# A change to a kernel

A Trainium2 kernel in raw Bass. Each change is traced through the code before it is run; then its result is given, and at the end why.

## The inputs

From the reference program:

~~~python
D_MODEL = 2048
BATCH = 1
SEQ = 256
DEPTH = 1
CHUNK = 64
N_MIXERS = 3
HEAD_DIM = 64
ROPE_THETA = 10000.0
MAX_START_FRAME = 4096
RMS_EPS = 1e-6
SUBLN_EPS = 1e-5
MASK_VALUE = -1e30
SWA_WINDOW = 128
SWA_WINDOW_CHUNKS = SWA_WINDOW // CHUNK
SWA_Q_HEADS = D_MODEL // HEAD_DIM
SWA_KV_HEADS = 8
SWA_GROUP = SWA_Q_HEADS // SWA_KV_HEADS
DIFF_HEADS = D_MODEL // (2 * HEAD_DIM)
DIFF_Q_BLOCK = 128
RWKV_HEAD = 64
RWKV_HEADS = D_MODEL // RWKV_HEAD
RWKV_DECAY_LORA = 96
RWKV_AAA_LORA = 96
RWKV_GATE_LORA = 256
RWKV_LNX_EPS = 64e-5
FFN_HIDDEN = ((8 * D_MODEL // 3 + 255) // 256) * 256
N_SWA_LAYERS = (DEPTH + N_MIXERS - 1) // N_MIXERS
N_DIFF_LAYERS = (DEPTH + N_MIXERS - 2) // N_MIXERS
N_RWKV_LAYERS = DEPTH // N_MIXERS
kernel_name = "hybrid_swa_diff_rwkv7_adaln_sandwich"
~~~

The reference program's inputs, by name, type and shape:

~~~text
x: float32 [1, 256, 2048]
c: float32 [1, 2048]
positions: int32 [1, 256]
mod_w: float32 [1, 2048, 12288]
mod_b: float32 [1, 12288]
norm_g: float32 [1, 4, 2048]
ffn_w_in: float32 [1, 2048, 11264]
ffn_w_out: float32 [1, 5632, 2048]
swa_w_qkv: float32 [1, 2048, 3072]
swa_w_o: float32 [1, 2048, 2048]
swa_sinks: float32 [1, 32]
diff_w_qkv: float32 [0, 2048, 6144]
diff_w_o: float32 [0, 2048, 2048]
diff_lambda: float32 [0, 4, 64]
diff_subln_g: float32 [0, 128]
rwkv_mu: float32 [0, 6, 2048]
rwkv_w_rkv: float32 [0, 3, 2048, 2048]
rwkv_w_o: float32 [0, 2048, 2048]
rwkv_w0: float32 [0, 2048]
rwkv_w1: float32 [0, 2048, 96]
rwkv_w2: float32 [0, 96, 2048]
rwkv_a0: float32 [0, 2048]
rwkv_a1: float32 [0, 2048, 96]
rwkv_a2: float32 [0, 96, 2048]
rwkv_g1: float32 [0, 2048, 256]
rwkv_g2: float32 [0, 256, 2048]
rwkv_k_k: float32 [0, 2048]
rwkv_k_a: float32 [0, 2048]
rwkv_r_k: float32 [0, 32, 64]
rwkv_lnx_g: float32 [0, 2048]
rwkv_lnx_b: float32 [0, 2048]
~~~

## The kernel

This version passes the check below. Parts that the changes do not touch are left out, as marked.

~~~python
from contextlib import ExitStack
import concourse.bass as bass
from concourse import mybir
P = 128
F32 = mybir.dt.float32
F32R = mybir.dt.float32r
I32 = mybir.dt.int32
ACT = mybir.ActivationFunctionType
ALU = mybir.AluOpType
AX = mybir.AxisListType
D = 2048
T = 256
HB = T // P
KT = D // P
N = 512
NB = D // N
HD = 64
HALF = HD // 2
CHUNK = 64
QH = D // HD
# ... lines 21 to 23 left out
FB = F // N
# ... lines 25 to 30 left out
MHALF = D // 2
# ... lines 32 to 38 left out
PI_IN = 3.1415925
TWO_PI = (6.28125, 0.0019350051879882812, 3.0199188e-07)
# ... lines 41 to 47 stand in the diff
        def sem(name):
            return ctx.enter_context(nc.semaphore(name))
# ... lines 50 to 56 left out
        cb = sb("cb", [P, D])
# ... lines 58 to 66 left out
        ones = sb("ones", [P, P])
        gcol = sb("gcol", [P, 4, KT])
        mbias = sb("mbias", [P, 6 * KT])
        modT = sb("modT", [P, 6 * KT])
        acol = sb("acol", [P, KT])
        vcol = sb("vcol", [P, KT])
# ... lines 73 to 86 left out
        def at(name, kb, shape, dt=F32):
            return nc.alloc_sbuf_tensor_at(name, shape, dt, offset=base + int(kb * 1024))
# ... lines 89 to 91 left out
        posf = at("posf", 73, [P, HB])
        freq = at("freq", 73.5, [P, HALF])
        ccol = at("ccol", 64, [P, KT])
        ccz = at("ccz", 78, [P, KT, 32])
        gacc = at("gacc", 67, [P, 2, N])
        graw = [at(f"graw{s}", 8 * s, [P, GP * N])[:, :] for s in range(GRING)]
        oThi = at("oThi", 0, [P, KT, T], F32R)
        oTlo = at("oTlo", 16, [P, KT, T], F32R)
        qs = at("qs", 32, [P, HB, N])
        qs0 = at("qs0", 70, [P, HB, N])
        q1a, q1b, q1c = (at(f"q1{e}", kb, [P, HB, N]) for e, kb in (("a", 74), ("b", 32), ("c", 36)))
        qr = at("qr", 36, [P, HB, N])
# ... lines 104 to 109 stand in the diff
        vS = at("vS", 60, [P, KVW])
        pS = at("pS", 62, [P, 2, 2, 4, P])
        pT = at("pT", 70, [P, 2, 2, N])
        whi_g = at("whi_g", 0, [P, WP, N], F32R)
        wlo_g = at("wlo_g", 16, [P, WP, N], F32R)
        whi_in = at("whi_in", 0, [P, 2, WP, N], F32R)
        wlo_in = at("wlo_in", 16, [P, 2, WP, N], F32R)
# ... lines 117 to 123 stand in the diff
        guT = at("guT", 0, [P, FT, T])
        diag3 = at("diag3", 44, [P, 8, P])
        sg = at("sg", 72, [P, HB, N])
        gu = at("gu", 76, [P, HB, N])
        ps = ctx.enter_context(nc.psum_tensor("ps", [P, 8, N], F32))
# ... lines 129 to 131 left out
        w_loaded = [sem(f"w_loaded{s}") for s in range(WRING)]
        hi_done, lo_half, lo_done = sem("hi_done"), sem("lo_half"), sem("lo_done")
        pe_done = sem("pe_done")
        m_loaded = [sem(f"m_loaded{s}") for s in range(MRING)]
        g_loaded = [sem(f"g_loaded{s}") for s in range(GRING)]
        gate_loaded = [sem(f"gate_loaded{s}") for s in range(2)]
        late_loaded = [sem(f"late_loaded{s}") for s in range(4)]
        acc_step = sem("acc_step")
        cz_zero, g_step, g_evac, reduced, mod_added = (
            sem(n) for n in ("cz_zero", "g_step", "g_evac", "reduced", "mod_added"))
        cb_in, g_in, gain_in, cb_pe = sem("cb_in"), sem("g_in"), sem("gain_in"), sem("cb_pe")
        c_in, k_in, x_in, x1_in = sem("c_in"), sem("k_in"), sem("x_in"), sem("x1_in")
        consts = sem("consts")
        id_zero, id_done = sem("id_zero"), sem("id_done")
        silu_c = sem("silu_c")
        setup = sem("setup")
        sines = sem("sines")
        tables = sem("tables")
        xsq, xms, xrs, xn, xt, nT_done = (sem(n) for n in ("xsq", "xms", "xrs", "xn", "xt", "nT_done"))
        a1, hf_done, hhi_done, h_ready = (sem(n) for n in ("a1", "hf_done", "hhi_done", "h_ready"))
        half_done, half_evac = sem("half_done"), sem("half_evac")
        q1_pe, q1_evac, q1_add, q1_sum = sem("q1_pe"), sem("q1_evac"), sem("q1_add"), sem("q1_sum")
        rope_a, rope_b, rope_c = sem("rope_a"), sem("rope_b"), sem("rope_c")
        zeros, v_shift = sem("zeros"), sem("v_shift")
        qk_pe, qT_done, kT_done = sem("qk_pe"), sem("qT_done"), sem("kT_done")
        sc_pe, rmax, m_ready, es_sum, es_done = (
            sem(n) for n in ("sc_pe", "rmax", "m_ready", "es_sum", "es_done"))
        p_exp, den_sum, r_ready, p_act = (
# ... lines 160 to 165 stand in the diff
        hf2, hhi2, h2_ready, a2 = (sem(n) for n in ("hf2", "hhi2", "h2_ready", "a2"))
        nq_done, f3_done, h3_hi, h3_ready = sem("nq_done"), sem("f3_done"), sem("h3_hi"), sem("h3_ready")
        f_half, silu_done, gu_done, gu_pe, guT_done = (
            sem(n) for n in ("f_half", "silu_done", "gu_done", "gu_pe", "guT_done"))
        gk_hi, gk_lo = sem("gk_hi"), sem("gk_lo")
        y2_bank, y2sq, y2sum, y2ms, y2rs, y2_step, y2_gated, y2_diag, y2_pe, y2_act, stored = (
            sem(n) for n in ("y2_bank", "y2sq", "y2sum", "y2ms", "y2rs", "y2_step", "y2_gated", "y2_diag", "y2_pe", "y2_act", "stored"))
# ... lines 173 to 176 left out
        def split_of(q, s):
# ... lines 178 to 180 left out
            if g in (36, 37):
                e = slice(8 * (g - 36), 8 * (g - 35))
                return [t[:, e].rearrange("p (w a) t -> p w (a t)", w=WP) for t in (hThi, hTlo)]
            if g == 40:
                return whi_m, wlo_m
# ... lines 186 to 191 stand in the diff
        @block.sync
        def _(sp):
            def load_w(q, s, src, first=False):
# ... lines 195 to 197 left out
                sp.dma_start(raw[:, s], src).then_inc(w_loaded[s], 16)
            def load_g(n, j):
# ... lines 200 to 202 left out
                sp.dma_start(graw[p % GRING], mod_h[n, j]).then_inc(g_loaded[p % GRING], 16)
            def load_m(n, j):
# ... lines 205 to 207 left out
                src = mod_w[bass.ds(4 * (n - 4 if isinstance(n, int) and n < 8 else n - 8) + f, 1), :,
                            half * MHALF:(half + 1) * MHALF]
                sp.dma_start(mraw[:, j % 4], src.rearrange("a p k -> p (a k)")).then_inc(m_loaded[j % 4], 16)
            def block_src(w, r, col):
                return w[bass.ds(col, 1), r].rearrange("a p t n -> p (a t) n")
            sp.dma_start(ccol[:, :], cT).then_inc(c_in, 16)
            sp.dma_start(cb[0:1, :], crow).then_inc(cb_in, 16)
            def load_first_w(g):
                load_w(g // 4, g % 4, block_src(w_qkv, g // 4, (NB, 0, NB + 1, 1)[g % 4]), first=g < 4)
            def load_block(g):
                if g < 24:
                    src = block_src(w_qkv, g % 4, g // 4 - 2)
                elif g < 40:
                    n, k = WO_ORDER[g - 24]
                    src = block_src(w_o, k, n)
                elif g < 56:
                    c, r = F_FIRST[g - 40]
                    src = block_src(w_in, r, (0, FB, 1, FB + 1)[c])
                else:
                    src = block_src(w_in, g - 56, 2)
# ... lines 228 to 330 left out
            with sp.Fori(0, FT // 4) as i:
                for s in range(4):
                    src = w_out.rearrange("(k s p) (a n) -> s p k a n", p=P, s=4, n=N)[s][:, bass.ds(i, 1)]
# ... lines 334 to 341 left out
        def _(act):
            A = nc.scalar.activation
            def hi(q, s):
# ... lines 345 to 354 left out
                A(split_of(q, s)[0], raw[:, s], ACT.Copy).then_inc(hi_done, 1)
            act.dma_start(mbias[:], modbT).then_inc(g_in, 16)
            for b in range(HB):
                act.dma_start(x0[:, b], x[b * P:(b + 1) * P, :]).then_inc(x_in, 16)
            act.dma_start(gcol[:], gT).then_inc(gain_in, 16)
            for dst, src in ((posi, pos), (freq, invf), (sinkp, sinks)):
                act.dma_start(dst[:], src).then_inc(k_in, 16)
# ... lines 362 to 371 left out
            for b in range(HB):
                act.wait_ge(xrs, b + 1)
# ... lines 374 to 383 stand in the diff
                    A(nT[:, 4 * r:4 * r + 4, b * P:(b + 1) * P],
                      ps[:, X_BANKS[4 * b + r]].rearrange("p (k t) -> p k t", t=P), ACT.Copy).then_inc(nT_done, 1)
            def half_ready(sig, count, q, b):
                if b == 0:
                    act.wait_ge(sig, count)
                else:
                    act.wait_ge(pe_done, 4 * q + 4)
            def q1_part(c, b):
# ... lines 392 to 395 left out
                A((q1a, q1b, q1c)[c][:, b], ps[:, 6 + c % 2], ACT.Copy).then_inc(q1_evac, 1)
            def kqv_out(e, b):
# ... lines 398 to 400 left out
                A((qs, qs0, vr)[e][:, b], ps[:, 2 * e + b], ACT.Copy).then_inc(half_evac, 1)
            sums_out(0)
            hi(0, 0)
            for c in range(4):
                act.wait_ge(hf_done, c + 1)
                A(hThi[:, 4 * c:4 * c + 4], nT[:, 4 * c:4 * c + 4], ACT.Copy).then_inc(hhi_done, 1)
# ... lines 407 to 460 left out
            def evac_q(i, b):
                if b == 0:
                    act.wait_ge(rope_c, i + 1)
                half_ready(half_done, i + 2, 2 + i, b)
                A(qs[:, b], ps[:, b], ACT.Copy).then_inc(half_evac, 1)
# ... lines 466 to 474 left out
            act.wait_ge(half_evac, 6)
# ... lines 476 to 489 left out
            evac_q(2, 0)
            hi_of(20)
# ... lines 492 to 497 stand in the diff
            normalise(1, 0)
            normalise(1, 1)
            hi_of(23)
            pT_out(1)
            qT_out(2)
# ... lines 503 to 508 stand in the diff
            evac_q(3, 1)
            hi_of(25)
            normalise(2, 0)
# ... lines 512 to 523 stand in the diff
                    act.wait_ge(half_evac, 10 + 2 * w + b + 1)
                    if w or b:
# ... lines 526 to 538 left out
            hi_of(30)
# ... lines 540 to 563 stand in the diff
            hi_of(39)
# ... lines 565 to 568 left out
            def squares_x1(b):
                for e in range(4):
                    cs = slice(e * N, (e + 1) * N)
# ... lines 572 to 583 left out
            def h2_hi(n):
# ... lines 585 to 590 left out
                A(hThi[:, 4 * r:4 * r + 4, b * P:(b + 1) * P],
                  hf[:, n % 2].rearrange("p (k t) -> p k t", t=P), ACT.Copy).then_inc(hhi2, 1)
# ... lines 593 to 633 left out
            A(guT[:, 0:4, 0:P], ps[:, 2].rearrange("p (k t) -> p k t", t=P), ACT.Copy).then_inc(guT_done, 1)
            hi(14, 0)
            def f1(i, tail):
                q = 10 + 2 * i
                for u in range(2):
                    for s in range(4):
# ... lines 640 to 642 left out
                        if u == 0 and s == 1:
                            act.wait_ge(gu_pe, 2 * i - 1)
                            A(guT[:, bass.ds(4 * i - 4, 4), 0:P],
                              ps[:, 6].rearrange("p (k t) -> p k t", t=P), ACT.Copy).then_inc(guT_done, 1)
                        if u == 0 and s == 3:
                            act.wait_ge(gu_done, 2 * i)
                            for b in range(HB):
# ... lines 650 to 656 stand in the diff
                    act.wait_ge(guT_done, 2 * (FB - 1))
                A(hThi[:, s], guT[:, bass.ds(4 * i + s, 1)].rearrange("p k t -> p (k t)"),
                  ACT.Copy).then_inc(gk_hi, 1)
# ... lines 660 to 663 left out
            A(guT[:, 4 * FB - 4:4 * FB, 0:P], ps[:, 6].rearrange("p (k t) -> p k t", t=P),
              ACT.Copy).then_inc(guT_done, 1)
            q2 = G_F2 // 4
            def f2(i, end=False):
                for s in range(4):
# ... lines 669 to 671 left out
                    elif not end:
# ... lines 673 to 682 left out
                  accum_out=ssq[:, n // NB, n % NB:n % NB + 1]).then_inc(y2sq, 1)
# ... lines 684 to 690 stand in the diff
                A(x1[:, b, 3 * N:], ps[:, b], ACT.Copy).then_inc(y2_act, 1)
# ... lines 692 to 700 left out
        def _(dve):
# ... lines 702 to 720 left out
            count = [0]
# ... lines 722 to 827 left out
            def max_and_sinks(i, x):
# ... lines 829 to 842 left out
                V.tensor_tensor(esink[:, x].rearrange("p u t -> p (u t)"),
                                negm[:, x].rearrange("p u t -> p (u t)"),
                                sinkp[:, 16 * i + 8 * x:16 * i + 8 * x + 8], ALU.add).then_inc(es_sum, 1)
            def denominator(i, u):
                dve.wait_ge(p_exp, 2 * i + u + 1)
                dve.wait_ge(es_done, 2 * i + u + 1)
                V.tensor_tensor(den[:, u], den[:, u], esink[:, u], ALU.add).then_inc(den_sum, 1)
                dve.wait_ge(den_sum, 2 * i + u + 1)
                V.reciprocal(den[:, u], den[:, u]).then_inc(r_ready, 1)
            def oT_lo(i):
                for x in range(2):
                    dve.wait_ge(oThi_done, 2 * i + x + 1)
                    hi4 = oThi[:, 4 * i:4 * i + 4, x * P:(x + 1) * P]
# ... lines 856 to 866 stand in the diff
                next(turned)
# ... lines 868 to 870 left out
            keys = rope_parts(0, half_evac, 2, qs, kr[:])
# ... lines 872 to 874 left out
            first_q = rope_parts(1, half_evac, 4, qs0, qr[:])
# ... lines 876 to 902 left out
            mods(42, 1)
# ... lines 904 to 910 stand in the diff
            mods(46, 1)
# ... lines 912 to 917 left out
            denominator(2, 1)
# ... lines 919 to 928 stand in the diff
            max_and_sinks(3, 1)
# ... lines 930 to 938 left out
            oT_lo(3)
# ... lines 940 to 966 stand in the diff
                V.tensor_scalar(stat[:, 6 + b:7 + b], ssq[:, b, 3:4], 1.0 / D, stat[:, 4 + b:5 + b], ALU.mult,
                                ALU.add).then_inc(yms, 1)
            def residual(b):
                dve.wait_ge(z_done, 3 + b)
                dve.wait_ge(yrs, 2 * b + 1)
                for e in range(4):
                    cs = slice(e * N, (e + 1) * N)
                    V.scalar_tensor_tensor(x1[:, b, cs], y[:, b, cs], rstd[:, b:b + 1], x1[:, b, cs], ALU.mult,
                                           ALU.add).then_inc(x1_done, 1)
# ... lines 976 to 980 left out
                V.tensor_reduce(stat[:, b:b + 1], ssq[:, b], AX.X, ALU.add).then_inc(ychain, 1)
                dve.wait_ge(ychain, 3 + b)
                V.tensor_scalar(stat[:, 8 + b:9 + b], stat[:, b:b + 1], 1.0 / D, RMS_EPS, ALU.mult,
                                ALU.add).then_inc(yms, 1)
            def norm_x1(b):
                dve.wait_ge(yrs, 2 * b + 2)
                for e in range(2 - b):
                    cs = slice(e * D // 2, (e + 1) * D // 2)
                    V.tensor_scalar(y[:, b, cs], x1[:, b, cs], rstd[:, 2 + b:3 + b], None,
                                    ALU.mult).then_inc(n2_dve, 1)
# ... lines 991 to 1011 left out
            dve.wait_ge(half_evac, 14)
            dve.wait_ge(ysq, 4)
            gate(slice(0, 2 * N), 2)
# ... lines 1015 to 1021 stand in the diff
            dve.wait_ge(ychain, 2)
            dve.wait_ge(acc_step, MPN * 10)
            V.scalar_tensor_tensor(acol[:, 0:12], modT[:, 4 * KT:4 * KT + 12], 1.0, gcol[:, 2, 0:12], ALU.add,
                                   ALU.mult).then_inc(a2, 1)
# ... lines 1026 to 1082 left out
            def f1(i, with_mod, tail):
# ... lines 1084 to 1096 left out
                for b in range(HB):
# ... lines 1098 to 1102 left out
                    V.tensor_tensor(gu[:, b], sg[:, b], ps[:, 2 + b], ALU.mult).then_inc(gu_done, 1)
            def gk_low(i, s):
                dve.wait_ge(gk_hi, 4 * i + s + 1)
                V.tensor_tensor(hTlo[:, s], guT[:, bass.ds(4 * i + s, 1)].rearrange("p k t -> p (k t)"),
                                hThi[:, s].bitcast(F32), ALU.subtract).then_inc(gk_lo, 1)
# ... lines 1108 to 1114 stand in the diff
            f1(FB - 1, False, True)
            dve.wait_ge(gu_pe, 2 * FB)
# ... lines 1117 to 1119 left out
            def f2(i, end=False):
                for s in range(4):
# ... lines 1122 to 1124 left out
                    elif not end:
# ... lines 1126 to 1131 left out
            def gated_y2(b, *es):
                for e in es:
                    dve.wait_ge(y2sq, NB * b + e + 1)
                    V.tensor_tensor(gated(b, e), ps[:, NB * b + e], grow[:, e * N:(e + 1) * N],
                                    ALU.mult).then_inc(y2_gated, 1)
            def mean_y2(b):
                dve.wait_ge(y2sq, NB * (b + 1))
                V.tensor_reduce(stat[:, 2 + b:3 + b], ssq[:, b], AX.X, ALU.add).then_inc(y2sum, 1)
                dve.wait_ge(y2sum, b + 1)
                V.tensor_scalar(stat[:, 10 + b:11 + b], stat[:, 2 + b:3 + b], 1.0 / D, RMS_EPS, ALU.mult,
                                ALU.add).then_inc(y2ms, 1)
# ... lines 1143 to 1158 left out
        def _(pool):
# ... lines 1160 to 1170 left out
            def diagonals(dst, rnd):
                G.tensor_tensor(dst[:], ident[:].unsqueeze(1).broadcast_to([P, 8, P]),
                                vcol[:, bass.ds(8 * rnd, 8)].unsqueeze(2).broadcast_to([P, 8, P]),
                                ALU.mult).then_inc(diag_done, 1)
            def load_gate(p):
                if p >= 28:
                    pool.wait_ge(pe_done, p - 4)
                    pool.dma_start(glate[p % 4], mod_h[p // GP, p % GP]).then_inc(late_loaded[p % 4], 16)
# ... lines 1179 to 1184 left out
                pool.dma_start(graw[(1, 3)[p % 2]], mod_h[p // GP, p % GP]).then_inc(gate_loaded[p % 2], 16)
# ... lines 1186 to 1196 left out
            load_gate(27)
            load_gate(28)
# ... lines 1199 to 1208 stand in the diff
                inv_root(rstd[:, dst:dst + 1], stat[:, src:src + 1], yrs)
            rstds(0)
            rstds(1)
# ... lines 1212 to 1220 stand in the diff
            pool.wait_ge(y2ms, 2)
            inv_root(rstd[:, 5:6], stat[:, 11:12], y2rs)
        @block.tensor
        def _(pe):
            mm = nc.tensor.matmul
# ... lines 1226 to 1236 left out
            def project(q, s, hT, lT, bank, half_sig, bank_free=None, slot=None, halves=(0, 1), ends=(0, 3),
                        tiles=range(WP)):
                r = s if slot is None else slot
                for b in halves:
                    if s == ends[0] and bank_free is not None:
                        pe.wait_ge(bank_free[0], bank_free[1] + b)
                    for t in tiles:
# ... lines 1244 to 1246 left out
                        last = three(ps[:, bank + b], hT[:, k, b * P:(b + 1) * P], lT[:, k, b * P:(b + 1) * P],
                                     q, r, t, s == ends[0] and t == 0, s == ends[1] and t == WP - 1)
                    if s == ends[1] and b == 0:
                        last.then_inc(half_sig, 1)
                if 1 in halves and WP - 1 in tiles:
                    last.then_inc(pe_done, 1)
            def turn(dst, src):
                return nc.tensor.transpose(dst, src, ident[:, :])
            def sums(n, js):
                for j in js:
                    p = GP * n + j
                    pe.wait_ge(g_loaded[p % GRING], 16 * (p // GRING + 1))
                    if n >= 2 and j == 0:
                        pe.wait_ge(mod_added, n - 1)
                        pe.wait_ge(q1_evac, 2 * n - 2)
                    for t in range(4):
# ... lines 1263 to 1284 stand in the diff
                    if j == 0:
                        pe.wait_ge(oT_ready, 8)
                for t in range(4):
                    last = mm(ps[32 * t:32 * t + 32, bank], ccz[:, 4 * j + t],
                              src[:, t * N:(t + 1) * N], start=j == 0, stop=j == GP - 1)
                last.then_inc(g_step, 1)
            pe.wait_ge(consts, 1)
            pe.wait_ge(cb_in, 16)
            for e in range(NB):
                mm(ps[:, e], ones[0:1, :], cb[0:1, e * N:(e + 1) * N], start=True, stop=True).then_inc(cb_pe, 1)
# ... lines 1295 to 1298 left out
            for b in range(HB):
                pe.wait_ge(xn, b + 1)
                for r in range(4):
                    if 4 * b + r >= 6:
                        pe.wait_ge(nT_done, 4 * b + r - 5)
                    for t in range(4):
                        last = turn(ps[:, X_BANKS[4 * b + r], t * P:(t + 1) * P], x0[:, b, (4 * r + t) * P:(4 * r + t + 1) * P])
                    last.then_inc(xt, 1)
                sums(0, (2 + b,))
            columns(0)
            def last_q(c, b):
# ... lines 1310 to 1313 left out
                for t in range(WP):
# ... lines 1315 to 1317 left out
                    last = three(ps[:, 6 + (b if c == 3 else c % 2)], hThi[:, k, b * P:(b + 1) * P],
# ... lines 1319 to 1336 left out
            def p_turn(i):
                for x in range(2):
                    for u in range(2):
                        pe.wait_ge(p_act, 4 * i + 2 * x + u + 1)
                        for t in range(4):
                            last = turn(ps[:, 2 + 2 * x + u, t * P:(t + 1) * P], pS[:, x, u, t])
                        last.then_inc(pt_pe, 1)
            def k_turn():
                pe.wait_ge(rope_c, 1)
                pe.wait_ge(half_evac, 4)
                for i in range(4):
                    for b in range(HB):
                        last = turn(ps[:, 2 + i // 2, (2 * (i % 2) + b) * P:(2 * (i % 2) + b + 1) * P],
# ... lines 1350 to 1352 left out
            def q_turn(i):
# ... lines 1354 to 1358 left out
                for pr in range(4):
                    for b in range(HB):
                        last = turn(ps[:, 2 + pr // 2, (2 * (pr % 2) + b) * P:(2 * (pr % 2) + b + 1) * P],
# ... lines 1362 to 1364 left out
            def scores(i):
# ... lines 1366 to 1370 left out
                for x in range(2):
                    for y2 in range(2):
                        c = 2 * x + y2
                        keys = slice(max(c - 1, 0) * CHUNK, (c + 1) * CHUNK)
                        for w in range(2):
                            for u in range(2):
                                rows = slice(u * HD, (u + 1) * HD)
                                t = 2 * y2 + w
                                last = mm(ps[:, 2 + 2 * x + u, t * P:t * P + keys.stop - keys.start],
                                          qT[rows, c, 2 * w:2 * w + 2].rearrange("p m q -> p (m q)"),
                                          kT[rows, i, keys], start=True, stop=True)
                    last.then_inc(sc_pe, 1)
            def outputs(i):
# ... lines 1384 to 1386 left out
                for x in range(2):
                    for y2 in range(2):
                        c = 2 * x + y2
                        for u in range(2):
                            cols = slice((2 * i + u) * HD, (2 * i + u + 1) * HD)
                            o = ps[u * HD:(u + 1) * HD, 4 + x].rearrange("p (m t) -> p m t", m=4)
                            v = (vr[0:CHUNK, 0, cols], vr[:, 0, cols], vS[:, cols], vr[:, 1, cols])[c]
                            rows = slice(0, CHUNK if c == 0 else P)
                            last = mm(o[:, :, y2 * CHUNK:(y2 + 1) * CHUNK], v,
                                      pT[rows, x, u, y2 * 256:(y2 + 1) * 256], start=True, stop=True)
                    last.then_inc(pv_pe, 1)
            def q_block(g, halves=(0, 1)):
                project(g // 4, g % 4, hThi, hTlo, 0, half_done, (half_evac, 1 if g < 20 else 7), halves=halves)
            def o_block(g, halves=(0, 1), ends=(0, 3), tiles=range(WP)):
                n, k = WO_ORDER[g - 24]
# ... lines 1402 to 1408 stand in the diff
            project(3, 3, hThi, hTlo, 4, half_done, slot=2, halves=(0,))
            k_turn()
# ... lines 1411 to 1416 left out
            gate_sums(16)
            q_block(16, (1,))
            q_block(17, (0,))
            gate_sums(17)
            q_block(17, (1,))
            gate_sums(18)
# ... lines 1423 to 1427 left out
            gate_sums(19)
            q_block(19, (0,))
            scores(1)
# ... lines 1431 to 1437 stand in the diff
            p_turn(1)
            gate_sums(22)
# ... lines 1440 to 1442 left out
            gate_sums(23)
            q_block(22, (1,))
# ... lines 1445 to 1451 stand in the diff
            o_block(24, (0,))
            gate_sums(27)
            o_block(24, (1,))
# ... lines 1455 to 1461 stand in the diff
            scores(3)
            o_block(26, (1,))
            o_block(27)
            o_block(28)
            o_block(29, (0,))
            p_turn(3)
# ... lines 1468 to 1492 stand in the diff
            def norm_turn(b, rs):
                for r in rs:
# ... lines 1495 to 1501 left out
                    for t in range(4):
                        k = 4 * r + t
                        last = turn(ps[:, H2_BANKS[n], t * P:(t + 1) * P], y[:, b, k * P:(k + 1) * P])
                    last.then_inc(n2_pe, 1)
# ... lines 1506 to 1512 stand in the diff
            norm_turn(0, (2, 3))
            def gu_turn(i, bank=6):
                for b in range(HB):
                    pe.wait_ge(gu_done, 2 * (i - 1) + b + 1)
                    for t in range(4):
                        last = turn(ps[:, bank + b, t * P:(t + 1) * P], gu[:, b, t * P:(t + 1) * P])
                    last.then_inc(gu_pe, 1)
# ... lines 1520 to 1535 left out
            def f1(i, tail):
# ... lines 1537 to 1539 left out
                    if s == 1:
                        gu_turn(i)
# ... lines 1542 to 1551 stand in the diff
            gu_turn(FB)
            def f2(i, first, end):
# ... lines 1554 to 1556 left out
                def part(s, b):
                    tok = slice(b * P, (b + 1) * P)
                    for n in range(NB):
                        if b == 0 and n % 2 == 0:
                            split_ready(G_F2 // 4 + i, s, n // 2)
                        if first and s == 0 and b == 0 and n == 0:
                            pe.wait_ge(silu_done, 2 * FB)
# ... lines 1564 to 1570 stand in the diff
                                     first and s == 0, end and s == 3)
                        if end and s == 3:
                            last.then_inc(y2_bank, 1)
                    return last
                for s in range(2 if end else 4):
                    hidden_ready(s)
                    for b in range(HB):
                        last = part(s, b)
                    last.then_inc(pe_done, 1)
# ... lines 1580 to 1589 left out
            for b in range(HB):
# ... lines 1591 to 1593 left out
                mm(ps[:, b], ident[:, :], x1[:, b, 3 * N:], start=True, stop=False)
                pe.wait_ge(y2_diag, b + 1)
                pe.wait_ge(y2_gated, NB * (b + 1))
                mm(ps[:, b], diag3[:, b], gated(b, 3), start=False, stop=True).then_inc(y2_pe, 1)
# ... lines 1598 to 1601 left out
PE_FREES = {12: 8, 14: 11, 36: 24, 37: 24, 38: 35, 39: 36, 40: 35, 41: 37, 42: 38, 43: 40, 44: 42, 45: 43}
# ... lines 1603 to 1608 stand in the diff
MOD_DVE, MOD_ACT = (0, 4, 5), (1, 2, 6)
def kernel(**inputs):
    import numpy as np
# ... lines 1612 to 1614 left out
    def cols(a):
        return np.ascontiguousarray(a.reshape(-1, P).T)
    def blocks(w):
        a = np.asarray(w)[0]
        a = a.reshape(KT // WP, WP, P, a.shape[1] // N, N).transpose(3, 0, 2, 1, 4)
# ... lines 1620 to 1623 left out
    invf = (np.float32(1.0) / np.power(np.float32(10000.0), power)).astype(np.float32)
    heads = np.arange(QH).reshape(4, 2, 4).transpose(0, 2, 1).reshape(-1)
    rows = (heads[:, None] * HD + np.arange(HD)).reshape(-1)
    sinks = np.asarray(inputs["swa_sinks"])[0].reshape(4, 2, 2, 2).transpose(3, 0, 1, 2)
    sinks = np.broadcast_to(sinks[:, None, :, None, :, None], (2, CHUNK, 4, 2, 2, 2, 2)).reshape(P, 2 * QH)
    w_qkv = np.array(inputs["swa_w_qkv"])
    w_qkv[..., :D] = w_qkv[..., rows]
    w_o = np.asarray(inputs["swa_w_o"])[:, rows]
    arrays = {
        "x": x,
        "crow": np.ascontiguousarray(np.asarray(inputs["c"]).reshape(1, D)),
        "cT": cols(inputs["c"][0]),
        "mod_h": np.concatenate([np.asarray(inputs["mod_w"])[0][:, a:a + D].reshape(GP, 4, P, 4, N)
                                 .transpose(3, 0, 2, 1, 4).reshape(4, GP, P, 4 * N) for a in (0, 2 * D)]),
        "pos": np.ascontiguousarray(np.asarray(inputs["positions"])[0].reshape(HB, P).T),
        "invf": np.ascontiguousarray(np.broadcast_to(invf, (P, HALF))),
# ... lines 1640 to 1646 stand in the diff
        "w_in": blocks(inputs["ffn_w_in"]),
        "w_out": np.ascontiguousarray(inputs["ffn_w_out"][0]),
# ... lines 1649 to 1654 left out
    args.append(nc.dram_tensor("out_0", (T, D), mb.dt.float32, kind="ExternalOutput").ap())
    build(nc, *args)
    r = run(nc, [feed], core_ids=[0])
    return r.results[0]["out_0"].reshape(1, T, D)
~~~

## The check

Each version is built for the chip and then run in the instruction-level simulator with its race detector on. The run must end, and the outputs must be finite and agree with the reference within bounds. A version can fail by a data race, a semaphore race, a deadlock, NaN or inf, wrong values, a read of memory that it has not written, or a refusal by the build. The simulator fills memory that was never written with NaN and refuses most reads of bytes that still belong to an earlier tile.

## Change 1, to the kernel above

~~~diff
--- before.py
+++ after.py
@@ -41,7 +41,7 @@
 ROUND = 12582912.0
 def after(q, s, n=1):
     return q + (s + n) // 4, (s + n) % 4
-def build(nc, x, crow, cT, mod_h, pos, invf, mod_w, modbT, gT, w_qkv, w_o, sinks, w_in, w_out, out):
+def build(nc, x, crow, cT, mod_h, pos, invf, mod_w, modbT, gbias, gT, grows, w_qkv, w_o, sinks, w_in, w_out, out):
     with ExitStack() as ctx:
         def sb(name, shape, dt=F32):
             return ctx.enter_context(nc.sbuf_tensor(name, shape, dt))
@@ -104,6 +104,7 @@
         rtmp = at("rtmp", 40, [P, HB, N])
         kr = at("kr", 44, [P, HB, KVW])
         gacc2 = at("gacc2", 44, [P, 2, N])
+        gacc3 = at("gacc3", 42, [P, N])
         qT = at("qT", 48, [P, 4, 4, CHUNK])
         kT = at("kT", 52, [P, 4, T])
         vr = at("vr", 56, [P, HB, KVW])
@@ -117,7 +118,6 @@
         y = at("y", 32, [P, HB, D])
         x1 = at("x1", 48, [P, HB, D])
         grow = at("grow", 64, [P, D])
-        diag1 = at("diag1", 72, [P, 8, P])
         junk = at("junk", 76, [P, N])
         hf = at("hf", 76, [P, 2, 4 * P])
         nq3 = at("nq3", 72, [P, 4, T])
@@ -160,6 +160,7 @@
             sem(n) for n in ("p_exp", "den_sum", "r_ready", "p_act"))
         pt_pe, pt_act = sem("pt_pe"), sem("pt_act")
         pv_pe, oThi_done, oT_ready = sem("pv_pe"), sem("oThi_done"), sem("oT_ready")
+        bias_in, rows_in, rows_pe, rows_done = sem("bias_in"), sem("rows_in"), sem("rows_pe"), sem("rows_done")
         vc, diag_done, diag_pe, grow_done = sem("vc"), sem("diag_done"), sem("diag_pe"), sem("grow_done")
         ysq, ychain, yms, yrs, z_done = sem("ysq"), sem("ychain"), sem("yms"), sem("yrs"), sem("z_done")
         x1_done, x1sq, n2_act, n2_dve, n2_pe, hf2_act = (sem(n) for n in ("x1_done", "x1sq", "n2_act", "n2_dve", "n2_pe", "hf2_act"))
@@ -186,6 +187,8 @@
             if g in (41, 42, 43):
                 return ((whi[:, 0], wlo[:, 0]), (whi[:, 1], wlo[:, 1]), (whi_in[:, 0], wlo_in[:, 0]))[g - 41]
             return whi[:, s % 2], wlo[:, s % 2]
+        def gate_acc(n):
+            return (gacc2[:, 0], gacc2[:, 1], gacc3[:, :], gacc2[:, 0])[n - 4]
         def piece_of(j):
             return 2 * (j // 4) + j % 2, j // 2 % 2
         block = ctx.enter_context(nc.Block())
@@ -374,10 +377,19 @@
                 A(x0[:, b], x0[:, b], ACT.Copy, scale=rstd[:, b:b + 1]).then_inc(xn, 1)
             def sums_out(n):
                 act.wait_ge(g_step, GP * (n + 1))
+                if n >= 4:
+                    if n == 6:
+                        act.wait_ge(rope_c, 5)
+                    if n == 7:
+                        act.wait_ge(rows_pe, 1)
+                    A(gate_acc(n), ps[:, (6, 7, 6, 5)[n - 4]], ACT.Copy).then_inc(g_evac, 1)
+                    return
                 if n >= 2:
                     act.wait_ge(reduced, n - 1)
-                sums = gacc if n < 4 else gacc2
-                A(sums[:, n % 2], ps[:, 6 + n % 2 if n < 7 else 5], ACT.Copy).then_inc(g_evac, 1)
+                A(gacc[:, n % 2], ps[:, 6 + n % 2], ACT.Copy).then_inc(g_evac, 1)
+            def gate_bias(n):
+                act.wait_ge(g_evac, n + 1)
+                act.dma_start(gate_acc(n)[1:2, :], gbias[n - 4:n - 3, :]).then_inc(bias_in, 16)
             for b in range(HB):
                 for r in range(4):
                     act.wait_ge(xt, 4 * b + r + 1)
@@ -492,6 +504,7 @@
             probs(1, 0)
             sums_out(4)
             evac_q(2, 1)
+            gate_bias(4)
             hi_of(21)
             probs(1, 1)
             hi_of(22)
@@ -503,6 +516,7 @@
             oT_out(1)
             sums_out(5)
             hi_of(24)
+            gate_bias(5)
             probs(2, 0)
             evac_q(3, 0)
             probs(2, 1)
@@ -512,12 +526,15 @@
             normalise(2, 1)
             hi_of(26)
             sums_out(6)
+            gate_bias(6)
             def copy_y(w, bank):
                 for b in range(HB):
                     if b == 0:
                         act.wait_ge(half_done, 6 + w)
                     else:
                         act.wait_ge(pe_done, (32, 33, 36)[w])
+                    if w:
+                        act.wait_ge(rows_pe, 2 + w)
                     A(y[:, b, w * N:(w + 1) * N], ps[:, bank + b], ACT.Copy).then_inc(half_evac, 1)
             def square_y(w):
                 for b in range(HB):
@@ -540,24 +557,23 @@
             pT_out(3)
             oT_out(3)
             hi_of(31)
-            def grow_evac(rnd, b0, n0):
+            def grow_evac(rnd, b0):
                 for e in range(2):
-                    act.wait_ge(diag_pe, n0 + 2 * rnd + e + 1)
+                    act.wait_ge(diag_pe, 2 * rnd + e + 1)
                     A(grow[:, bass.ds((2 * rnd + e) * N, N)], ps[:, b0 + e],
                       ACT.Copy).then_inc(grow_done, 1)
+            sums_out(7)
             hi_of(32)
+            gate_bias(7)
             hi_of(33)
-            sums_out(7)
             copy_y(0, 0)
             square_y(0)
             hi_of(34)
             copy_y(1, 6)
-            grow_evac(0, 4, 0)
             hi_of(35)
             act.wait_ge(g_step, 32)
             hi_of(36)
             square_y(1)
-            grow_evac(1, 6, 0)
             hi_of(37)
             hi_of(38)
             copy_y(2, 2)
@@ -650,7 +666,7 @@
                                 half_ready(f_half, 2 * i + 1, q, b)
                                 A(sg[:, b], ps[:, b], ACT.Silu).then_inc(silu_done, 1)
                         if tail and u == 1 and s in (0, 2):
-                            grow_evac(s // 2, 4, 4)
+                            grow_evac(s // 2, 4)
             def gk(i, s):
                 act.wait_ge(pe_done, G_F2 + 4 * i + s - 3)
                 if isinstance(i, int) and i == 0 and s == 0:
@@ -684,7 +700,7 @@
             def scale_diagonal(b):
                 act.wait_ge(y2rs, b + 1)
                 if b == 0:
-                    act.wait_ge(diag_pe, 8)
+                    act.wait_ge(diag_pe, 4)
                 A(diag3[:, b], ident[:, :], ACT.Copy, scale=rstd[:, 4 + b:5 + b]).then_inc(y2_diag, 1)
             def last_column(b):
                 act.wait_ge(y2_pe, b + 1)
@@ -856,11 +872,11 @@
                     V.tensor_tensor(oTlo[:, 4 * i:4 * i + 4, x * P:(x + 1) * P],
                                     ps[:, 4 + x].rearrange("p (a t) -> p a t", t=P), hi4.bitcast(F32),
                                     ALU.subtract).then_inc(oT_ready, 1)
-            def gate_mod(c):
-                bank = (6, 7, 6, 5)[c]
-                cols = slice(2 * KT + 4 * c, 2 * KT + 4 * c + 4)
-                dve.wait_ge(reduced, 5 + c)
-                V.tensor_tensor(modT[:, cols], ps[:, bank, 0:4], mbias[:, cols], ALU.add).then_inc(mod_added, 1)
+            def gate_row(n):
+                cols = slice((n - 4) * N, (n - 3) * N)
+                dve.wait_ge(rows_pe, n - 3)
+                dve.wait_ge(rows_in, 16)
+                V.tensor_tensor(grow[:, cols], ps[:, ROW_BANKS[n - 4]], grow[:, cols], ALU.mult).then_inc(rows_done, 1)
             def rope_q(i):
                 turned = rope_parts(1 + i, half_evac if i > 1 else q1_sum, 2 * (2 + i) if i > 1 else 2, qs, qr[:])
                 next(turned)
@@ -904,7 +920,6 @@
             rope_q(2)
             denominator(1, 1)
             lo_of(22)
-            gate_mod(0)
             mods(43, 3)
             lo_of(23)
             oT_lo(1)
@@ -919,10 +934,8 @@
             lo_of(25)
             rope_q(3)
             mods(51, 2)
-            gate_mod(1)
             lo_of(26)
             mods(53, 2)
-            gate_mod(2)
             oT_lo(2)
             lo_of(27)
             max_and_sinks(3, 0)
@@ -940,27 +953,28 @@
             mods(66, 1)
             lo_of(31)
             mods(67, 2)
+            gate_row(4)
             lo_of(32)
             mods(69, 2)
+            gate_row(5)
             lo_of(33)
             mods(71, 2)
+            gate_row(6)
             lo_of(34)
-            gate_mod(3)
-            dve.wait_ge(oT_ready, 8)
-            dve.wait_ge(mod_added, 8)
-            V.tensor_tensor(vcol[:, :], modT[:, 2 * KT:3 * KT], gcol[:, 1], ALU.mult).then_inc(vc, 1)
+            gate_row(7)
             mods(73, 2)
             lo_of(35)
             mods(75, 2)
             lo_of(36)
             mods(77, 2)
             def gate(cols, count):
-                dve.wait_ge(grow_done, count)
+                dve.wait_ge(rows_done, count)
                 V.tensor_tensor(y[:, :, cols], y[:, :, cols],
                                 grow[:, cols].unsqueeze(1).broadcast_to([P, HB, cols.stop - cols.start]),
                                 ALU.mult).then_inc(z_done, 1)
             def z_last(b):
                 dve.wait_ge(ysq, 7 + b)
+                dve.wait_ge(rows_done, 4)
                 V.tensor_tensor(y[:, b, 3 * N:], ps[:, b], grow[:, 3 * N:], ALU.mult).then_inc(z_done, 1)
             def norm_y(b):
                 dve.wait_ge(ysq, 7 + b)
@@ -1015,7 +1029,7 @@
             lo(9, 2)
             lo(9, 3)
             dve.wait_ge(ysq, 6)
-            gate(slice(2 * N, 3 * N), 4)
+            gate(slice(2 * N, 3 * N), 3)
             V.tensor_reduce(stat[:, 12:14], ssq[:, :, 0:3], AX.X, ALU.add).then_inc(ychain, 1)
             dve.wait_ge(ychain, 1)
             V.tensor_scalar(stat[:, 4:6], stat[:, 12:14], 1.0 / D, RMS_EPS, ALU.mult, ALU.add).then_inc(ychain, 1)
@@ -1108,7 +1122,6 @@
             for i in range(2, 6):
                 f1(i, True, False)
             dve.wait_ge(acc_step, MPN * 16)
-            dve.wait_ge(diag_done, 2)
             V.tensor_tensor(vcol[:, :], modT[:, 5 * KT:6 * KT], gcol[:, 3], ALU.mult).then_inc(vc, 1)
             with dve.Fori(6, FB - 1) as i:
                 f1(i, False, False)
@@ -1199,10 +1212,8 @@
             load_gate(29)
             load_gate(30)
             load_gate(31)
-            pool.wait_ge(vc, 1)
-            diagonals(diag1, 0)
-            pool.wait_ge(diag_pe, 2)
-            diagonals(diag1, 1)
+            pool.wait_ge(pv_pe, 8)
+            pool.dma_start(grow[:, :], grows).then_inc(rows_in, 16)
             def rstds(n):
                 pool.wait_ge(yms, n + 1)
                 dst, src = n % 2 * 2 + n // 2, 6 + n % 2 * 2 + n // 2
@@ -1212,9 +1223,9 @@
             rstds(2)
             rstds(3)
             pool.wait_ge(lo_done, 4 * (10 + 2 * (FB - 1)) + 4)
-            pool.wait_ge(vc, 2)
+            pool.wait_ge(vc, 1)
             diagonals(diag3, 0)
-            pool.wait_ge(diag_pe, 6)
+            pool.wait_ge(diag_pe, 2)
             diagonals(diag3, 1)
             pool.wait_ge(y2ms, 1)
             inv_root(rstd[:, 4:5], stat[:, 10:11], y2rs)
@@ -1263,22 +1274,30 @@
                         last = mm(ps[32 * t:32 * t + 32, 6 + n % 2], ccz[:, 4 * j + t],
                                   graw[p % GRING][:, t * N:(t + 1) * N], start=j == 0, stop=j == GP - 1)
                     last.then_inc(g_step, 1)
-            def columns(n, bank=None):
+            def columns(n):
                 pe.wait_ge(g_evac, n + 1)
-                if bank is None:
-                    bank = 6 + n % 2
-                acc = gacc if n < 4 else gacc2
                 for f in range(4):
-                    last = mm(ps[:, bank, f:f + 1], acc[:, n % 2, f * P:(f + 1) * P], ones[:, 0:1],
+                    last = mm(ps[:, 6 + n % 2, f:f + 1], gacc[:, n % 2, f * P:(f + 1) * P], ones[:, 0:1],
                               start=True, stop=True)
                 last.then_inc(reduced, 1)
+            def gate_rows(n):
+                pe.wait_ge(bias_in, 16 * (n - 3))
+                if n == 4:
+                    pe.wait_ge(oT_ready, 8)
+                elif n == 6:
+                    pe.wait_ge(g_evac, 8)
+                elif n == 5:
+                    pe.wait_ge(rows_done, 1)
+                else:
+                    pe.wait_ge(rows_done, 2)
+                mm(ps[:, ROW_BANKS[n - 4]], ones[:, :], gate_acc(n), start=True, stop=True).then_inc(rows_pe, 1)
             def gate_sums(p):
                 n, j = p // GP, p % GP
                 if p < 28:
                     src, bank = graw[(1, 3)[p % 2]], 6 + n % 2
                     pe.wait_ge(gate_loaded[p % 2], 16 * ((p - 16) // 2 + 1))
                     if j == 0:
-                        pe.wait_ge(*((q1_sum, n - 3) if n < 6 else (mod_added, 5)))
+                        pe.wait_ge(*((q1_sum, n - 3) if n < 6 else (g_evac, 5)))
                 else:
                     src, bank = glate[p % 4], 5
                     pe.wait_ge(late_loaded[p % 4], 16)
@@ -1402,7 +1421,7 @@
                 pe.wait_ge(oT_ready, 2 * k + 2)
                 bank = (0, 6, 2, 0)[n]
                 if n == 1 and k == 0:
-                    pe.wait_ge(mod_added, 7)
+                    pe.wait_ge(g_evac, 7)
                 free = ((half_evac, 9), None, (pt_act, 13), (half_evac, 11))[n]
                 project(g // 4, k, oThi, oTlo, bank, half_done, free, slot=g % 4, halves=halves, ends=ends,
                         tiles=tiles)
@@ -1431,7 +1450,6 @@
             q_block(19, (1,))
             gate_sums(20)
             q_block(20, (0,))
-            columns(4)
             q_block(20, (1,))
             gate_sums(21)
             q_block(21)
@@ -1445,7 +1463,6 @@
             scores(2)
             gate_sums(24)
             q_block(23, (0,))
-            columns(5)
             gate_sums(25)
             q_block(23, (1,))
             gate_sums(26)
@@ -1455,7 +1472,6 @@
             o_block(25, (0,))
             p_turn(2)
             o_block(25, (1,))
-            columns(6)
             q_turn(3)
             outputs(2)
             o_block(26, (0,))
@@ -1468,25 +1484,23 @@
             o_block(29, (1,))
             outputs(3)
             o_block(30)
-            gate_sums(28)
-            gate_sums(29)
+            for p in range(28, 32):
+                gate_sums(p)
+            gate_rows(4)
             o_block(31)
-            gate_sums(30)
-            gate_sums(31)
-            def spread(src, rnd, bank, n0):
-                pe.wait_ge(diag_done, n0 // 2 + rnd + 1)
+            gate_rows(5)
+            def spread(src, rnd, bank):
+                pe.wait_ge(diag_done, rnd + 1)
                 for e in range(2):
                     for k in range(4):
                         t = mm(ps[:, bank + e, k * P:(k + 1) * P], ones[:, :], src[:, 4 * e + k],
                                start=True, stop=True)
                     t.then_inc(diag_pe, 1)
             o_block(32)
-            columns(7, 5)
+            gate_rows(6)
             o_block(33)
-            spread(diag1, 0, 4, 0)
+            gate_rows(7)
             o_block(34)
-            pe.wait_ge(half_evac, 14)
-            spread(diag1, 1, 6, 0)
             o_block(35)
             for g in (36, 37, 38, 39):
                 o_block(g, (0,))
@@ -1506,7 +1520,7 @@
             for g in (38, 39, 36):
                 o_block(g, (1,), (2, 1))
             o_block(37, (1,), (2, 1), tiles=(0,))
-            pe.wait_ge(grow_done, 4)
+            pe.wait_ge(rows_done, 4)
             pe.wait_ge(half_evac, 16)
             norm_turn(0, (0, 1))
             o_block(37, (1,), (2, 1), tiles=(1, 2, 3))
@@ -1542,10 +1556,10 @@
                 for s in range(4):
                     project(q + 1, s, hThi, hTlo, 2, f_half, (gu_done, 2 * i - 1))
                     if tail and s == 0:
-                        spread(diag3, 0, 4, 4)
+                        spread(diag3, 0, 4)
                     if tail and s == 2:
-                        pe.wait_ge(grow_done, 6)
-                        spread(diag3, 1, 4, 4)
+                        pe.wait_ge(grow_done, 2)
+                        spread(diag3, 1, 4)
             with pe.Fori(2, FB - 1) as i:
                 f1(i, False)
             f1(FB - 1, True)
@@ -1564,7 +1578,7 @@
                         if first and s == 0 and b == 0 and n == 2:
                             pe.wait_ge(gu_done, 2 * FB)
                         if first and s == 0 and b == 1 and n == 0:
-                            pe.wait_ge(grow_done, 8)
+                            pe.wait_ge(grow_done, 4)
                         if first and s == 0 and b == 1 and n == 2:
                             pe.wait_ge(guT_done, 2 * FB)
                         last = three(ps[:, 4 * b + n], hThi[:, s, tok], hTlo[:, s, tok], G_F2 // 4 + i, s, n,
@@ -1603,6 +1617,7 @@
 WO_ORDER = [(0, 0), (0, 1), (1, 0), (1, 1), (0, 2), (1, 2), (2, 0), (0, 3), (1, 3)]
 WO_ORDER += [(2, 1), (2, 2), (2, 3), (3, 0), (3, 1), (3, 2), (3, 3)]
 GATED_ORDER = [(0, 0), (0, 1), (0, 2), (0, 3), (1, 0), (1, 1), (1, 2), (1, 3)]
+ROW_BANKS = (4, 4, 5, 4)
 X_BANKS = (0, 1, 2, 3, 4, 5, 0, 1)
 F_MOD = [(0, 1), (2,), (3,), (4, 5), (6,), (7,), (), ()]
 H2_BANKS = [4, 5, 6, 7, 4, 5, 6, 7]
@@ -1640,7 +1655,9 @@
         "mod_w": np.concatenate([np.asarray(inputs["mod_w"])[0][:, a:b].T.reshape(-1, P, D)
                                  for a, b in ((D, 2 * D), (3 * D, 6 * D))]),
         "modbT": cols(inputs["mod_b"][0]),
+        "gbias": np.ascontiguousarray(np.asarray(inputs["mod_b"])[0][2 * D:3 * D].reshape(4, N)),
         "gT": np.ascontiguousarray(gains),
+        "grows": np.ascontiguousarray(np.broadcast_to(np.asarray(inputs["norm_g"])[0, 1], (P, D))),
         "w_qkv": blocks(w_qkv),
         "w_o": blocks(w_o),
         "sinks": np.ascontiguousarray(sinks),
~~~

### Trace

1. The diff in order.
 - `build` takes `gbias` and `grows`.
 - `gacc3` at 42 KB, 2 KB; `diag1` goes.
 - New semaphores `bias_in`, `rows_in`, `rows_pe`, `rows_done`; `gate_acc(n)` maps 4..7 to gacc2[0], gacc2[1], gacc3, gacc2[0].
 - `sums_out` for n>=4 gets new waits and targets; `gate_bias(n)` DMAs one bias row into partition 1.
 - ACT: `gate_bias` is called for 4..7, `sums_out(7)` moves earlier, `copy_y` waits on `rows_pe`, the first pair of `grow_evac` goes and counts shift.
 - DVE: `gate_mod` becomes `gate_row`, `vcol`'s first use goes, `gate` and `z_last` wait on `rows_done`.
 - Pool: `diagonals(diag1)` becomes a DMA into `grow`; `vc` and `diag_pe` are renumbered.
 - PE: `columns` serves n<4 only; `gate_rows` uses `ROW_BANKS = (4, 4, 5, 4)`; bank waits are replaced and `spread` is renumbered.
 - Host: the two new arrays.

2. Arithmetic of the new gate. `gate_sums` uses 32-column slices of `ccz` and writes PSUM rows 32t..32t+31. The filling of `ccz` is left out. The old reduction with `ones[:, 0:1]` summed all 128 rows, so the total over rows is the gate sum. Does row 1 hold a needed term? Only if `ccz` has a nonzero second column; the name `cz_zero` and the 32-wide padding point to zeros. The bias then enters through row 1, and `mm(..., ones[:, :], gate_acc(n))` gives sum plus bias on every partition. `gate_row` multiplies by `grows`, the gain `norm_g[0,1]`. That equals the old `modT * gcol[:, 1]`. Output 512 fp32 is one bank, and DVE has one PSUM input. The values agree.

3. Bytes of the accumulators. `rtmp` is 40-44 KB, so `gacc3` (42-44) lies on its second half. ACT waits `rope_c` 5. Ropes 0,1 and `rope_q(1..3)` make five, the last in `rope_q(3)`, which DVE runs before `lo_of(26)` and whose input `evac_q(3, 1)` precedes on ACT. `y[:, 1]` is 40-48: columns w=1 are 42-44 and w=2 are 44-46. `copy_y(1,6)` waits `rows_pe` 3, the read of gacc3 by `gate_rows(6)`; `copy_y(2,2)` waits `rows_pe` 4, the second read of gacc2[0]. Column 3 at 46-48 was read by `gate_rows(5)`. These close. `sums_out(7)` rewrites gacc2[0] after `rows_pe` 1, the read by `gate_rows(4)`.

4. PSUM banks. Bank 4 held `outputs`; `gate_rows(4)` waits `oT_ready` 8. `gate_rows(5)` waits `rows_done` 1 and `gate_rows(7)` waits `rows_done` 2, both after DVE's bank 4 reads. `gate_rows(6)` uses bank 5, whose sums are read by `sums_out(7)`; it waits `g_evac` 8. Bank 6 for n=6 sums waits `g_evac` 5, and `o_block` n=1 on banks 6/7 waits `g_evac` 7. All are ordered.

5. `grow` by DMA: 64-72 KB overlaps `pS` (62-70) and `pT` (70-78). Pool waits `pv_pe` 8, the last `outputs(3)` reads, after `p_turn(3)`. `gate_row` waits `rows_in` 16, a single DMA on its own semaphore. The location of `glate` is left out, so its overlap cannot be judged. The DMA is issued once, so its count is sound.

6. Cycles? ACT `sums_out(7)` needs `g_step` 32 and `rows_pe` 1; PE reaches both after `o_block(30)` and needs `oT_ready` 8, with `oT_out(3)` earlier on ACT. DVE `gate_row(4)` follows `lo_of(31)`, and PE `gate_rows(5)` follows `o_block(31)`. `gate_rows(6)` needs `bias_in` 48 and `g_evac` 8, both issued by ACT by then. `gate_rows(7)` needs 64, issued after `hi_of(32)`. DVE `gate_row(7)` sits after `lo_of(34)`, while PE needs only blocks to 33. No cycle appears in the printed lines.

7. Final gate counts. `diag_pe` now totals 4: `spread` round 0 gives 2 and round 1 gives 4. Waits 2*rnd+e+1, 2 and 4 fit. `grow_done` 2 and 4 fit, and `diag_done` is rnd+1. `vc` 1 is now the only increment. The dropped wait `diag_done` 2 guarded a `vcol` reuse that no longer exists.

8. Is each wait on `bias_in` tied to its own DMA? The increment is `act.dma_start(gate_acc(n)[1:2, :], ...).then_inc(bias_in, 16)` for n=4,5,6,7; PE waits `16 * (n - 3)`. ACT issues n=4 after `evac_q(2, 1)`, n=5 after `hi_of(24)`, n=6 after `sums_out(6)`. Before n=5, ACT waits `g_evac` 6, which is an ACT evacuation count and says nothing about the n=4 DMA landing. No engine waits `bias_in` until `gate_rows(4)`, placed after `gate_sums(31)`.

9. Values at that wait: transfers 4, 5 and 6 can all be outstanding, 48 increments possible, and the wait asks for 16. Parts of 5 and 6 can supply 16 while row 1 of gacc2[0] is unlanded. Could the shared ACT queue order them? "DMA: Bandwidth & Descriptors" in the Trainium skill says completion is not FIFO per issuing engine and that in-flight DMAs sharing one semaphore can satisfy a wait early. So the queue does not close it. `gate_rows(5)` with 32 has the same gap against transfer 6. The wait for 48 is exact: transfer 7 is issued after `g_evac` 8 and may already be in flight, so it too can be met by 7's increments. Only 64 is total.

10. Contrast inside the kernel: `late_loaded` gives four one-shot loads four semaphores and `gate_loaded` has one per slot. `bias_in` is the only new counter with intermediate waits over overlapping DMAs.

11. Weighing: arithmetic, banks, byte reuse and progress hold in the printed lines. The `bias_in` 16 wait can be met by different transfers' increments in the program's own order, with no ordering edge. The forecast is a semaphore race at `gate_rows(4)`; the same gap also leaves the bias row read unordered, which would be the second way to report it.

Verdict before the run: it fails with a semaphore race (chance of passing: 10 in 100).

### Result

The version failed with a semaphore race.

~~~text
SemaphoreRace: PE (I-4456) waits for semaphore $181 bias_in >= 16, which can be met by Activation (I-1060) (incremented it to 16) and also by Activation (I-1177) (incremented it to 48): on hardware the wait may pass after either.
~~~

## Trying a fix

Steps 8 and 9 found it: PE's `bias_in` >= 16 in `gate_rows(4)` can be met by Activation's I-1060 (to 16) or I-1177 (to 48), increments of unordered transfers. Each bias DMA needs its predecessor's completion first; `gate_bias` supplies that for 16, 32 and 48 alike.

~~~diff
--- before.py
+++ after.py
@@ -390,4 +390,6 @@
             def gate_bias(n):
                 act.wait_ge(g_evac, n + 1)
+                if n > 4:
+                    act.wait_ge(bias_in, 16 * (n - 4))
                 act.dma_start(gate_acc(n)[1:2, :], gbias[n - 4:n - 3, :]).then_inc(bias_in, 16)
             for b in range(HB):
~~~

ACT now waits for 16, 32 and 48 before issuing transfers 5, 6 and 7, so every increment above a PE threshold is ordered after the ones that threshold counts. Each new wait depends only on DMAs already issued, so it adds no cycle, and no semaphore is added. The remaining risk is a fault hidden behind the first, chiefly the `grow` DMA against left-out placements such as `glate`. Chance of passing: 83 in 100.

The patched version passed the check.

The run confirms that the waits in `gate_bias` cure the fault; the patched version was not run on a chip. The change stays whole and no semaphore is added. The try says that each bias DMA needs its predecessor's completion first. That is stricter than the rule, since one semaphore for each transfer would also do. The patch gives up the overlap among the bias transfers, and ACT's later work stands behind the landings of the first three. The forecast's risk about `glate` was a guess at left-out lines, and the check found no fault there.

## Why change 1 failed

For a wait for at least a count that DMAs raise, an uncounted DMA increment is safe only when it is ordered after the wait or after the increments that the wait counted. The check applies this rule, and the Trainium skill's page "DMA: Bandwidth & Descriptors" gives its ground on silicon. Before the change the gate bias had no such counter: `gate_mod` added the bias from `mbias`, loaded by one DMA. On a chip the matmul could add a stale row 1 and give wrong gates; that is possible by the page, but was not run.

The trace in hindsight. Steps 8 and 9 decided it: one counter, four transfers and no wait on it by ACT between the issues. Step 9 has one false phrase, "The wait for 48 is exact": `gate_bias(7)` needs `g_evac` 8 but not PE's wait for 48, so its 16 can count toward 48, as the same sentence then admits. In the failing version only a wait for 64 would cover all four.

Step 2 rested on a guess about the left-out filling of `ccz`, and step 5 left the place of `glate` open. The patched version keeps both and passed the check. The further gaps at 32 and 48 are closed in the patched version.

To carry over. When a change issues several DMAs on one semaphore and waits for intermediate multiples of 16, check for each such wait that every transfer it does not count is issued after that wait, or after the transfers that it counts were waited for. A semaphore for each transfer avoids the question. A wait on a compute semaphore between the issues helps only where that semaphore's increment itself follows such a wait, as `rows_pe` 1 puts transfer 7 after PE's wait for 16.
